# A change to a kernel

A Trainium2 kernel in raw Bass for eight cores. Each change is traced through the code before it is run; then its result is given, and at the end why.

## The inputs

From the reference program:

~~~python
D_MODEL = 1024
BATCH = 1
SEQ = 512
DEPTH = 1
MLA_HEADS = 8
MLA_Q_LORA = 256
MLA_KV_LORA = 128
MLA_NOPE = 64
MLA_ROPE = 32
MLA_V = 64
Q_BLOCK = 128
ROPE_THETA = 10000.0
SWA_HEADS = 8
SWA_KV_HEADS = 2
SWA_HD = 64
WINDOW = 128
BLOCK = 128
REL_BUCKETS = 32
REL_MAX_DIST = 128
MEM_LEN = 256
MEM_HEADS = 4
MEM_HD = 128
N_BRANCH = 3
D_FF = 4 * D_MODEL
EPS = 1e-6
IN_SIZES = (
    MLA_Q_LORA,
    MLA_KV_LORA + MLA_ROPE,
    SWA_HEADS * SWA_HD,
    SWA_KV_HEADS * SWA_HD,
    SWA_KV_HEADS * SWA_HD,
    MEM_HEADS * MEM_HD,
    N_BRANCH * D_MODEL,
)
IN_COLS = sum(IN_SIZES)
kernel_name = "hybrid_mla_swa_mem_gated_block"
_drawn_inputs = setup_inputs
def setup_inputs(seed: int = 0) -> dict:
    key = jax.random.key(seed)
    ks = jax.random.split(key, 24)
    def nrm(k, shape, scale):
        return jax.random.normal(k, shape, jnp.float32) * scale
    def gain(k, shape):
        return 1.0 + 0.02 * jax.random.normal(k, shape, jnp.float32)
    L, D = DEPTH, D_MODEL
    return {
        "x": nrm(ks[0], (BATCH, SEQ, D), 1.0),
        "mem": nrm(ks[1], (BATCH, MEM_LEN, D), 1.0),
        "rel_bias": nrm(ks[2], (REL_BUCKETS, SWA_HEADS), 0.5),
        "attn_norm": gain(ks[3], (L, D)),
        "mem_norm": gain(ks[4], (L, D)),
        "w_in": nrm(ks[5], (L, D, IN_COLS), D ** -0.5),
        "b_gate": nrm(ks[6], (L, N_BRANCH * D), 0.02),
        "mla_q_norm": gain(ks[7], (L, MLA_Q_LORA)),
        "w_uq": nrm(ks[8], (L, MLA_Q_LORA, MLA_HEADS * (MLA_NOPE + MLA_ROPE)), MLA_Q_LORA ** -0.5),
        "mla_kv_norm": gain(ks[9], (L, MLA_KV_LORA)),
        "w_ukv": nrm(ks[10], (L, MLA_KV_LORA, MLA_HEADS * (MLA_NOPE + MLA_V)), MLA_KV_LORA ** -0.5),
        "attn_sinks": nrm(ks[11], (L, SWA_HEADS), 0.5),
        "w_mem_kv": nrm(ks[12], (L, D, 2 * MEM_HEADS * MEM_HD), D ** -0.5),
        "w_o_mla": nrm(ks[13], (L, MLA_HEADS * MLA_V, D), (MLA_HEADS * MLA_V) ** -0.5),
        "w_o_swa": nrm(ks[14], (L, SWA_HEADS * SWA_HD, D), (SWA_HEADS * SWA_HD) ** -0.5),
        "w_o_mem": nrm(ks[15], (L, MEM_HEADS * MEM_HD, D), (MEM_HEADS * MEM_HD) ** -0.5),
        "w_out": nrm(ks[16], (L, D, D), D ** -0.5),
        "mlp_norm": gain(ks[17], (L, D)),
        "w_up": nrm(ks[18], (L, D, D_FF), D ** -0.5),
        "w_down": nrm(ks[19], (L, D_FF, D), D_FF ** -0.5),
        "final_norm": gain(ks[20], (D,)),
    }
def setup_inputs(seed=0):
    import zlib
    import numpy as np
    out = dict(_drawn_inputs(seed))
    spreads = {}
    factors = {'attn_norm': 8.0,
     'mem_norm': 8.0,
     'b_gate': 8.0,
     'mla_q_norm': 8.0,
     'mla_kv_norm': 8.0,
     'attn_sinks': 169.847,
     'mlp_norm': 9.898,
     'final_norm': 25.964}
    for name, (base, spread) in spreads.items():
        noise = np.random.default_rng([zlib.crc32(name.encode()), seed]).standard_normal(out[name].shape)
        drawn = base * np.exp(spread * noise) if base else spread * noise
        out[name] = __import__('jax').numpy.asarray(drawn.astype(out[name].dtype))
    for name, factor in factors.items():
        out[name] = (out[name] * factor).astype(out[name].dtype)
    return out
~~~

## The kernel

This version passes the check below. Parts that the changes do not touch are left out, as marked.

~~~python
from contextlib import ExitStack
import numpy as np
import concourse.bass as bass
from concourse import mybir
F32 = mybir.dt.float32
F32R = mybir.dt.float32r
ALU = mybir.AluOpType
ACT = mybir.ActivationFunctionType
AX_X = mybir.AxisListType.X
P = 128
CORES = 8
D, S, M, FF = 1024, 512, 256, 4096
TOK = S // CORES
KD = D // P
HALF = D // 2
EPS = 1e-6
NEG = -(2.0 ** 100)
HM, DM = 4, 128
HS, DS, GS = 8, 64, 2
RS = HS // GS
HA, NOPE, ROPE, DV = 8, 64, 32, 64
QL, KVL = 256, 128
BUCKETS, WINDOW = 32, 128
KT = S // P
KW = 3 * TOK
OWN = 2 * TOK
DIST = 256
COL_KV = QL
COL_QS = COL_KV + KVL + ROPE
COL_KS = COL_QS + HS * DS
COL_VS = COL_KS + GS * DS
COL_QM = COL_VS + GS * DS
COL_G = COL_QM + HM * DM
NKV = KVL + ROPE + 2 * GS * DS
MLA, SWA, MEM = range(3)
PANEL = 4 * D
SLOTS = 7
SPLIT = 3
HPANEL = PANEL // 2
GAP = D
PANELS = (["w_mk", "w_mv", "w_kv", "w_cq", ("w_q", 0), ("w_q", 1)]
# ... lines 42 to 47 left out
PANEL_AT = {name: n for n, name in enumerate(PANELS)}
MLP0 = PANEL_AT[("w_up", 0)]
WIDTH = {"w_cq": KD * QL}
KV_HALF = KD // 2 * NKV
PACED = len(PANELS) - 7
def slot(n):
    return n if n < 2 else (2, 3, 4, 5, 0, 1, 6)[(n - 2) % SLOTS]
def before(n):
    return [slot(m) for m in range(n)].count(slot(n))
WHOLE = slice(0, HALF)
LAST_COLS = [slice(0, 256), slice(256, HALF)]
PIECES = [[(0, 2 * D, [(0, WHOLE), (1, WHOLE)]), (2 * D, 4 * D, [(2, WHOLE), (3, WHOLE)])],
          [(k * D, k * D + D, [(k, WHOLE)]) for k in range(3)]
          + [(3 * D + HALF * n, 3 * D + HALF * n + HALF, [(3, cols)]) for n, cols in enumerate(LAST_COLS)]]
C_ID, C_TRI, C_KCOS, C_KSIN, C_QCOS, C_QSIN, C_PARTS, C_HALVES, C_END = np.cumsum(
    [0, P, TOK, KT * 16, KT * 16, 16, 16, 3, 2]).tolist()
GM = 32
G_ATTN, G_MEM, G_Q, G_KV, G_MLP, G_END = np.cumsum([0, KD, KD, 2, 1, KD]).tolist()
U_QN, U_QR, U_UK, U_UV, U_END = np.cumsum(
    [0, 2 * HA * NOPE, 2 * HA * ROPE, HA // 2 * KVL, HA * DV]).tolist()
def hybrid_layer(nc, a):
    with ExitStack() as ctx:
        place = [-(-nc.sbuf_base // 32) * 32]
        def sb(name, width, at=None, dt=F32):
            off = place[0] if at is None else at
            if at is None:
                place[0] += -(-4 * width // 32) * 32
                assert place[0] <= nc.sbuf_usable_end, (name, place[0])
            return nc.alloc_sbuf_tensor_at(name, [P, width], dt, offset=off)[:, :], off
        def sem(name):
            return ctx.enter_context(nc.semaphore(name))
        ring, ring_at = sb("ring", SLOTS * PANEL)
        x_at, sq_at = ring_at + 4 * (SLOTS - 1) * PANEL, ring_at + 4 * (SLOTS - 2) * PANEL
        xT = sb("xT", KD * S, x_at)[0].rearrange("p (k n) -> p k n", k=KD)
        sq_x = sb("sq_x", KD * S, sq_at)[0].rearrange("p (k n) -> p k n", k=KD)
        sq_m = sb("sq_m", KD * M, sq_at - 4 * PANEL)[0].rearrange("p (k n) -> p k n", k=KD)
        rows_sb, _ = sb("rows_sb", DIST)
        gm, gm_at = sb("gm", GM + KD * M)
        gains, mT_at = gm[:, 0:G_END], gm_at + 4 * GM
        mT = gm[:, GM:].rearrange("p (k n) -> p k n", k=KD)
# ... lines 88 to 94 left out
        late = [early_at]
        def over(name, width, dt=F32):
            off = late[0]
            late[0] += -(-4 * width // 32) * 32
            return sb(name, width, off, dt)[0], off
        tab, _ = sb("tab", C_END)
        rel, _ = sb("rel", HS)
        hot, _ = sb("hot", DIST)
        mla_mask, _ = sb("mla_mask", S)
        pair, _ = sb("pair", P)
        seen, _ = sb("seen", S, early_at)
        sinks, _ = sb("sinks", RS)
        w_mla, _ = sb("w_mla", U_END)
        vec, vec_at = sb("vec", HALF)
        vec_parts, _ = sb("vec_parts", HALF, vec_at, F32R)
        vec_hi, _ = sb("vec_hi", HALF, mT_at, F32R)
        by_half, _ = sb("by_half", P, None, F32R)
        ones, _ = sb("ones", P)
        neg_half, _ = sb("neg_half", 1)
        km_flat, km_at = sb("kmT", HM * M)
        kmT = km_flat.rearrange("p (h n) -> p h n", h=HM)
        vm_flat, _ = sb("vm", 2 * HM * DM)
        vm = vm_flat.rearrange("p (t n) -> p t n", t=2)
        rep_m, _ = sb("rep_m", M)
        own = sb("own", KD * TOK)[0].rearrange("p (k n) -> p k n", k=KD)
        x_own, _ = sb("x_own", HALF)
# ... lines 121 to 125 left out
        ckvT_lo, _ = sb("ckvT_lo", S, mT_at, F32R)
        kpe_hi, _ = sb("kpe_hi", S, mT_at + 4 * HALF, F32R)
        qpe_hi, _ = sb("qpe_hi", HA * TOK, mT_at + 4 * HALF * 2, F32R)
        qpeT = sb("qpeT", HA * TOK, mT_at + 4 * HALF * 3, F32R)[0].rearrange("p (j n) -> p j n", j=4)
        bias = sb("bias", RS * KW)[0].rearrange("p (r n) -> p r n", r=RS)
        qsm, merge_at = over("qsm", HALF)
        cq, _ = over("cq", P)
        cqT = over("cqT", 2 * TOK)[0].rearrange("p (k n) -> p k n", k=2)
# ... lines 134 to 139 left out
        p_swa = over("p_swa", RS * KW)[0].rearrange("p (r n) -> p r n", r=RS)
# ... lines 141 to 159 left out
        y, _ = over("y", HALF)
# ... lines 161 to 166 left out
        x1, _ = sb("x1", HALF, kpeT_at)
        fgain, _ = sb("fgain", HALF, p_mla_at + 4 * HALF)
        out_sb, _ = sb("out_sb", HALF, p_mla_at + 4 * HALF * 2)
        junk, _ = sb("junk", HALF, p_mla_at + 4 * HALF * 3)
        junk_kv, _ = sb("junk_kv", P)
# ... lines 172 to 174 left out
                        ("sum_s", RS), ("esnk", RS), ("tot_s", RS), ("inv_s", RS), ("mx_a", 4), ("neg_a", 4),
                        ("sum_a", 4), ("inv_a", 4), ("ss1", 2), ("rs1", 1), ("ss2", 2), ("rs2", 1)):
            st[name] = sb(name, n)[0]
        ident = tab[:, C_ID:C_ID + P]
        later = tab[:, C_TRI:C_TRI + TOK]
        def both(table, n, width):
            return table.rearrange("p (t n) -> p t n", n=16).unsqueeze(2).broadcast_to([width, n, 2, 16])
        def slot_of(name):
            n = slot(PANEL_AT[name])
            return ring[:, n * PANEL:(n + 1) * PANEL]
        ps = ctx.enter_context(nc.psum_tensor("ps", [P, 8 * 512], F32))
        def bank(n, lo=0, hi=512):
            return ps[:, 512 * n + lo:512 * n + hi]
        skew = nc.dram_tensor("skew", [HS, DIST], F32)
        slot_in = [sem(f"slot_in{n}") for n in range(SLOTS)]
        half_in = [sem(f"half_in{n}") for n in range(SLOTS)]
        last_in = [[sem(f"last_in{n}_{k}") for k in range(len(PIECES[n]))] for n in range(2)]
# ... lines 192 to 197 left out
        seen_ready, mask_step, pair_done = sem("seen_ready"), sem("mask_step"), sem("pair_done")
        half_q_ready = sem("half_q_ready")
        mem_in, x_in = [sem("mem_in0"), sem("mem_in1")], [sem("x_in0"), sem("x_in1")]
        tab_in, quarter_in, rel_in, late_in = sem("tab_in"), sem("quarter_in"), sem("rel_in"), sem("late_in")
        ones_set = sem("ones_set")
        rows_ready, rows_copied, rows_out, bias_in, bias_done = (
            sem("rows_ready"), sem("rows_copied"), sem("rows_out"), sem("bias_in"), sem("bias_done"))
        mrs_spread, xrs_spread = sem("mrs_spread"), sem("xrs_spread")
        msq_done, madd_done, mss_ready, mrs_step = (
            sem("msq_done"), sem("madd_done"), sem("mss_ready"), sem("mrs_step"))
# ... lines 208 to 243 left out
        def arrived(n):
            return slot_in[slot(n)], 16 * (before(n) + (slot(n) >= SPLIT))
        def arrived_too(n):
            return half_in[slot(n)], 16 * ([slot(m) for m in range(MLP0, n + 1)].count(slot(n)) + (slot(n) < 2 * SPLIT))
        def whole(name):
            return panel_used, PANEL_AT[name] + 1
        block = ctx.enter_context(nc.Block())
        @block.sync
        def _(sp):
            def load_half(n):
                src = a["w_mk_second"] if n == 1 else a[PANELS[n // 2]][n % 2]
                sp.dma_start(ring[:, HPANEL * n:HPANEL * n + src.shape[-1]], src).then_inc(half_in[n], 16)
            def landed_for(n, piece):
                if n == len(PANELS) - 2:
                    return (arrived_too(n - 2), arrived(n - 1))[piece]
                return (arrived_too(n - 2), (last_in[0][0], 16), (last_in[0][0], 16), (last_in[0][1], 16), (last_in[0][1], 16))[piece]
            def load(n, half_after=None):
                name = PANELS[n]
                if before(n):
                    sp.wait_ge(panel_used, max(m for m in range(n) if slot(m) == slot(n)) + 1)
                src = a[name] if isinstance(name, str) else a[name[0]][name[1]]
                width = WIDTH.get(name, PANEL) if n < MLP0 else PANEL // 2
                sp.dma_start(slot_of(name)[:, 0:width], (src if n < MLP0 else src[0])[:, 0:width]).then_inc(slot_in[slot(n)], 16)
                if half_after:
                    sp.wait_ge(*half_after)
                if n >= MLP0:
                    sp.dma_start(slot_of(name)[:, width:], src[1][:, 0:width]).then_inc(half_in[slot(n)], 16)
            middle = GM + KD * M // 2
            for j, at in enumerate((slice(0, middle), slice(middle, GM + KD * M))):
                sp.dma_start(gm[:, at], a[f"gm{j}"]).then_inc(mem_in[j], 16)
            for j, landed in enumerate((half_in[0], quarter_in)):
                at = slice(HPANEL // 2 * j, HPANEL // 2 * j + HPANEL // 2)
                sp.dma_start(ring[:, at], a["w_mk_first"][j]).then_inc(landed, 16)
            load_half(1)
            load_half(2)
            sp.dma_start(tab, a["tab"]).then_inc(tab_in, 16)
            load_half(3)
            for j in range(2):
                sp.dma_start(xT[:, 4 * j:4 * j + 4, :], a["xT"][j]).then_inc(x_in[j], 16)
            load_half(4)
            load_half(5)
            load(3)
            sp.dma_start(w_mla, a["w_mla"]).then_inc(late_in, 16)
            sp.wait_ge(ones_set, 2)
            for b in range(4):
                sp.dma_start(vec[32 * b:32 * b + 4, :], a["vec"][4 * b:4 * b + 4, :]).then_inc(vec_in, 16)
            sp.dma_start(sinks, a["sinks"]).then_inc(late_in, 16)
            sp.wait_ge(mss_ready, 1)
            load(4)
            sp.wait_ge(rows_out, 16)
            for g in range(GS):
                sp.dma_start(bias[TOK * g:TOK * g + TOK, :, :],
                             bass.AP(skew, RS * g * DIST, [[1, TOK], [DIST, RS], [1, KW]])).then_inc(bias_in, 16)
            load(6)
            sp.wait_ge(xss_ready, 1)
            load(5)
            load(7)
            sp.wait_ge(panel_used, SPLIT)
            for n in range(8, PACED):
                load(n)
            for n in range(PACED, len(PANELS) - 2):
                sp.wait_ge(*arrived_too(n - 2))
                load(n, arrived(n - 1))
            for n in (len(PANELS) - 2, len(PANELS) - 1):
                name = PANELS[n]
                sp.wait_ge(panel_used, n - SLOTS + 1)
                for piece, (lo, hi, parts) in enumerate(PIECES[n == len(PANELS) - 1]):
                    if n == len(PANELS) - 2:
                        src = a["w_down"][name[1]][piece][:, 0:HPANEL]
                    else:
                        src = a["w_last"][piece] if parts[0][1] == WHOLE else a["w_last_cols"][LAST_COLS.index(parts[0][1])]
                    sp.wait_ge(*landed_for(n, piece))
                    sp.dma_start(slot_of(name)[:, lo:hi], src).then_inc(last_in[n - len(PANELS)][piece], 16)
            sp.wait_ge(out_ready, 1)
            sp.dma_start(a["out"][:, 0:HALF // 2], out_sb[:, 0:HALF // 2]).then_inc(out_done, 16)
            sp.wait_ge(out_done, 32)
        @block.gpsimd
        def _(pool):
            pool.memset(ones, 1.0).then_inc(ones_set, 1)
            pool.memset(vec, 0.0).then_inc(ones_set, 1)
            def rsqrt(buf, step):
                rows, n = buf.shape
                pool.wait_ge(half_ready, 1)
                pool.wait_ge(step, 1)
                pool.tensor_tensor(buf, buf, neg_half[0:rows, :].broadcast_to([rows, n]), ALU.pow).then_inc(step, 1)
            rsqrt(st["rs_m"], mrs_step)
            rsqrt(st["rs_x"], xrs_step)
            rsqrt(st["rs_kv"], kvrs_step)
            rsqrt(st["rs_q"], cqrs_step)
            rsqrt(st["rs1"], rs1_step)
            rsqrt(st["rs2"], rs2_step)
        @block.tensor
        def _(pe):
            def panel(name):
                pe.wait_ge(*arrived(PANEL_AT[name]))
                return slot_of(name)
            def dense(acc, name, act_of, first, last, ks=range(4)):
                w = panel(name).rearrange("p (k n) -> p k n", k=4)
                for k in ks:
                    if k == 2 and PANEL_AT[name] >= MLP0:
                        pe.wait_ge(*arrived_too(PANEL_AT[name]))
                    for half in range(2):
                        ins = pe.matmul(acc[TOK * half:TOK * half + TOK, :], act_of(k),
                                        w[:, k, HALF * half:HALF * half + HALF],
                                        start=first and k == 0, stop=last and k == 3)
                if 3 in ks:
                    ins.then_inc(panel_used, 1)
            def last_dense(acc, n, act_of):
                final = n == len(PANELS) - 1
                for piece, (lo, hi, parts) in enumerate(PIECES[final]):
                    pe.wait_ge(last_in[final][piece], 16)
                    w = slot_of(PANELS[n])[:, lo:hi].rearrange("p (k f n) -> p k f n", k=len(parts), f=2)
                    for at, (k, cols) in enumerate(parts):
                        for half in range(2):
                            ins = pe.matmul(acc[TOK * half:TOK * half + TOK, cols], act_of(k), w[:, at, half, :],
                                            start=False, stop=final and cols == LAST_COLS[-1])
                ins.then_inc(panel_used, 1)
            def mm3(dst, l_hi, l_lo, r_hi, r_lo, first, last):
                pe.matmul(dst, l_hi, r_hi, start=first, stop=False)
                pe.matmul(dst, l_lo, r_hi, start=False, stop=False)
                return pe.matmul(dst, l_hi, r_lo, start=False, stop=last)
            def split_half(n, k, blocks):
                width = HPANEL if n < 4 else KV_HALF
                if k % (blocks // 2) == 0:
                    pe.wait_ge(wlo_done, 2 * n + 1 + k // (blocks // 2))
                return [buf[:, 0:width].rearrange("p (k n) -> p k n", k=blocks)[:, k, :]
                        for buf in (w_hi[n % 2], w_lo[n])]
            def vector(acc, b, last):
                at = slice(32 * b, 32 * b + 4)
                return pe.matmul(acc, by_half[at, :], vec_parts[at, :], start=True, stop=last)
            def gate_half(b, j, n, ks=range(4)):
                if j == 0:
                    vector(bank(n), b, False)
                dense(bank(n), ("w_gate", 2 * b + j), lambda k: own[:, 4 * j + k, :], False, j == 1, ks)
            def square_sums(n, sq, tiles):
                for t in range(tiles):
                    last = pe.matmul(bank(n, 2 * t, 2 * t + 2), sq[:, 0, P * t:P * t + P], ones[:, 0:2], start=True, stop=True)
                return last
            def spread(dst, rstd, eye):
                return pe.matmul(dst, rstd.broadcast_to([rstd.shape[0], P]), eye, start=True, stop=True)
            pe.wait_ge(ones_set, 2)
            for _ in range(20):
                pe.matmul(bank(0, 0, P), ones, ones, start=True, stop=True)
            pe.wait_ge(rel_in, 48)
            pe.matmul(bank(7), ones[0:1, :], seen[0:1, :], start=True, stop=True).then_inc(seen_ready, 1)
            pe.matmul(bank(6, 0, DIST)[0:HS, :], rel[0:BUCKETS + 1, :], hot[0:BUCKETS + 1, :],
                      start=True, stop=True).then_inc(rows_ready, 1)
            for _ in range(20):
                pe.matmul(bank(0, 0, P), ones, ones, start=True, stop=True)
            for n in range(2):
                for i in range(2):
                    for k in range(KD):
# ... lines 396 to 405 left out
            for n in range(2, 4):
# ... lines 407 to 412 left out
                        last = mm3(bank(4 + t), m_hi[:, kk, at], m_lo[:, kk, at], w_h, w_l, kk == 0, kk == KD - 1)
                last.then_inc([half_used, panel_used][n - 2], 1)
                if n == 2:
                    pe.wait_ge(tab_in, 16)
                    pe.wait_ge(mrs_step, 2)
                    for t in range(2):
                        last = spread(bank(0, P * t, P * t + P), st["rs_m"][:, t:t + 1], ident)
# ... lines 420 to 424 left out
                half, c = divmod(k, 4)
                last = pe.transpose(bank(1 - half, P * c, P * c + P)[0:TOK, :], own[:, k, :], ident)
            last.then_inc(own_turned, 1)
            pe.wait_ge(rows_copied, 1)
            pe.wait_ge(mask_step, 1)
            for n in range(4, 2 * SPLIT):
                for t in range(KT):
# ... lines 432 to 434 left out
                    if n == 5 and t == 0:
                        pe.wait_ge(km_copied, 2)
                        pe.wait_ge(xadd_done, 3)
                        square_sums(3, sq_x, KT).then_inc(xss_ready, 1)
                    if n == 5 and t == 2:
                        pe.wait_ge(xrs_step, 2)
                        spread(bank(3, 256, 256 + TOK), st["rs_x"][0:TOK, 1:2],
                               ident[0:TOK, 0:TOK]).then_inc(xrs_spread, 1)
                    for k in range(4):
                        w_h, w_l = split_half(n, k, 4) if t == 0 else [
# ... lines 445 to 544 left out
            SCORE_BANK = [2, 5, 0, 1]
            def mla_scores(j0):
                for j in (j0, j0 + 1):
                    q_hi, q_lo = [q[:, j, :, :].rearrange("p e n -> p (e n)") for q in (qaT_hi, qaT_lo)]
                    mm3(bank(SCORE_BANK[j]), q_hi, q_lo, ckvT_hi, ckvT_lo, True, False)
                    pe.matmul(bank(SCORE_BANK[j]), qpeT[:, j, :], kpeT, start=False, stop=True).then_inc(sa_ready, 1)
# ... lines 551 to 577 left out
            def window_out(g, e):
                return bank(7, 256 + P * g, 256 + P * g + P)[DS * e:DS * e + DS, :].rearrange("p (r n) -> p r n", r=2)
# ... lines 580 to 588 left out
            PT_BANK = [6, 3, 2, 7]
            def turn_mla(j):
                pe.wait_ge(pa_done, j + 1)
                for t in range(KT):
                    last = pe.transpose(bank(PT_BANK[j], P * t, P * t + P), p_mla[:, j, P * t:P * t + P], ident)
                last.then_inc(pta_ready, 1)
# ... lines 595 to 614 left out
            def turn(src, banks, cs, ready):
                for c in cs:
                    ins = pe.transpose(bank(banks[c // 2], P * (c % 2), P * (c % 2) + P), src[:, P * c:P * c + P], ident)
                ins.then_inc(ready, 1)
# ... lines 619 to 648 left out
            def turn_up(i):
                pe.wait_ge(relu_done, i + 1)
                if i >= 2:
                    pe.wait_ge(ut_done, i - 1)
                for c in range(4):
                    last = pe.transpose(bank(2 + i % 2, P * c, P * c + P), u[i % 2][:, P * c:P * c + P], ident)
                last.then_inc(ut_ready, 1)
            def down(i, j):
                pe.wait_ge(ut_done, i + 1)
                at = slice(TOK * j, TOK * j + TOK)
                if i < 3:
                    dense(bank(6), ("w_down", 2 * i + j), lambda k: uT[i][:, k, at], False, False)
                else:
                    last_dense(bank(6), len(PANELS) - 2 + j, lambda k: uT[i][:, k, at])
# ... lines 663 to 682 left out
        def _(act):
            act.dma_start(rel[0:BUCKETS + 1, :], a["rel"]).then_inc(rel_in, 16)
            act.dma_start(seen[0:1, :], a["seen"]).then_inc(rel_in, 16)
            act.dma_start(hot[0:BUCKETS + 1, :], a["hot"]).then_inc(rel_in, 16)
            def split_w(n, pieces=(0, 1)):
                width = (HPANEL if n < 4 else KV_HALF) // 2
                act.wait_ge(half_in[n], 16)
                if n >= 2:
                    act.wait_ge([half_used, panel_used][n % 2], n // 2)
                for p in pieces:
                    if n == 0 and p == 1:
                        act.wait_ge(quarter_in, 16)
                    act.activation(w_hi[n % 2][:, width * p:width * p + width],
                                   ring[:, HPANEL * n + width * p:HPANEL * n + width * p + width],
                                   ACT.Copy).then_inc(whi_done, 1)
            act.wait_ge(ones_set, 1)
            act.activation(neg_half, ones[:, 0:1], ACT.Copy, scale=-0.5).then_inc(half_ready, 1)
            for j in range(2):
                act.wait_ge(mem_in[j], 16)
# ... lines 702 to 705 left out
            split_w(1)
            for j in range(2):
                act.activation(sq_m[:, 4 * j:4 * j + 4, :], mT[:, 4 * j:4 * j + 4, :], ACT.Square).then_inc(msq_done, 1)
            act.wait_ge(rows_ready, 1)
            act.activation(rows_sb[0:HS, :], bank(6, 0, DIST)[0:HS, :], ACT.Copy).then_inc(rows_copied, 1)
            act.wait_ge(rows_copied, 1)
            act.dma_start(skew.ap(), rows_sb[0:HS, :]).then_inc(rows_out, 16)
            split_w(2)
            split_w(3)
            def square_x(j):
                act.wait_ge(x_in[j // 2], 16)
                act.activation(sq_x[:, 2 * j:2 * j + 2, :], xT[:, 2 * j:2 * j + 2, :], ACT.Square).then_inc(xsq_done, 1)
            def raise_x(j):
                for k in range(4 * j, 4 * j + 4):
                    act.activation(x_hi[:, k, :], xT[:, k, :], ACT.Copy,
                                   scale=gains[:, G_ATTN + k:G_ATTN + k + 1]).then_inc(xhi_done, 1)
# ... lines 722 to 729 left out
            for half in range(2):
                act.activation(x_own[TOK * half:TOK * half + TOK, :], bank(1 - half)[0:TOK, :], ACT.Copy).then_inc(own_kept, 1)
            split_w(5)
            act.wait_ge(*whole("w_mv"))
            act.wait_ge(vec_in, 16 * 4)
            act.activation(vec_hi, vec, ACT.Copy).then_inc(rowhi_done, 1)
            act.wait_ge(mrs_step, 2)
            for t in range(2):
                act.activation(vm[:, t, :], bank(4 + t), ACT.Copy, scale=st["rs_m"][:, t:t + 1]).then_inc(vm_copied, 1)
            KV_BANK = [6, 7, 0, 1]
# ... lines 740 to 757 left out
            def tanh(b, n):
                act.wait_ge(*whole(("w_gate", 2 * b + 1)))
                act.activation(gate[b], bank(n), ACT.Tanh, scale=0.5).then_inc(gate_done, 1)
# ... lines 761 to 787 left out
            def exp_mla(j):
                act.wait_ge(nega_done, j + 1)
                act.activation(p_mla[:, j, :], p_mla[:, j, :], ACT.Exp, bias=st["neg_a"][:, j:j + 1],
                               accum_out=st["sum_a"][:, j:j + 1]).then_inc(expa_done, 1)
# ... lines 792 to 803 left out
            PT_BANK = [6, 3, 2, 7]
# ... lines 805 to 830 left out
        def _(dve):
# ... lines 832 to 834 left out
            def mean(dst, src, width, step):
                dve.tensor_scalar(dst, src, 1.0 / width, EPS, ALU.mult, ALU.add).then_inc(step, 1)
            def bits(ap):
                return ap.bitcast(F32)
            def split_w(n, pieces=(0, 1)):
                width = (HPANEL if n < 4 else KV_HALF) // 2
                for p in pieces:
                    at = slice(width * p, width * p + width)
                    dve.wait_ge(whi_done, 2 * n + p + 1)
                    dve.tensor_tensor(w_lo[n][:, at], ring[:, HPANEL * n + width * p:HPANEL * n + width * p + width],
                                      bits(w_hi[n % 2][:, at]), ALU.subtract).then_inc(wlo_done, 1)
            def copy_km(j):
                dve.wait_ge(*(whole("w_mk") if j else (half_used, 1)))
                dve.tensor_tensor(kmT[:, 2 * j:2 * j + 2, :], bank(2 + j).rearrange("p (h n) -> p h n", h=2),
                                  rep_m.unsqueeze(1).broadcast_to([P, 2, M]), ALU.mult).then_inc(km_copied, 1)
            def fold(sq, step):
                for n, blocks in enumerate((4, 2, 1)):
                    if n:
                        dve.wait_ge(step, n)
                    dve.tensor_tensor(sq[:, 0:blocks, :], sq[:, 0:blocks, :], sq[:, blocks:2 * blocks, :],
                                      ALU.add).then_inc(step, 1)
            for j in range(2):
                for k in range(4 * j, 4 * j + 4):
# ... lines 858 to 860 left out
                split_w(0, (j,))
            split_w(1)
            dve.wait_ge(seen_ready, 1)
            dve.tensor_copy(mla_mask, bank(7)).then_inc(mask_step, 1)
            dve.wait_ge(msq_done, 2)
            fold(sq_m, madd_done)
            split_w(2)
            dve.wait_ge(tab_in, 16)
            dve.wait_ge(mask_step, 1)
            own_keys = mla_mask[:, OWN:OWN + TOK]
            dve.tensor_tensor(own_keys, own_keys, later, ALU.add).then_inc(mask_step, 1)
            dve.wait_ge(ones_set, 2)
            dve.tensor_tensor(pair.rearrange("p (f n) -> p f n", f=2), ident[:, 0:TOK].unsqueeze(1).broadcast_to([P, 2, TOK]),
                              ident[:, TOK:P].unsqueeze(1).broadcast_to([P, 2, TOK]), ALU.add).then_inc(pair_done, 1)
            for half in range(2):
                at = slice(TOK * half, TOK * half + TOK)
# ... lines 877 to 881 left out
            def split_x(j):
                ks = slice(4 * j, 4 * j + 4)
                dve.wait_ge(x_in[j], 16)
                dve.tensor_copy(own[:, ks, :], xT[:, ks, OWN + TOK - 1:OWN - 1:-1]).then_inc(own_step, 1)
                dve.wait_ge(own_step, j + 1)
                dve.wait_ge(xsq_done, 2 * j + 2)
                for k in range(4 * j, 4 * j + 4):
                    dve.wait_ge(xhi_done, k + 1)
                    dve.scalar_tensor_tensor(x_lo[:, k, :], xT[:, k, :], gains[:, G_ATTN + k:G_ATTN + k + 1],
                                             bits(x_hi[:, k, :]), ALU.mult, ALU.subtract).then_inc(xlo_done, 1)
# ... lines 892 to 904 left out
                              ALU.mult).then_inc(own_step, 2)
            dve.wait_ge(xss_ready, 1)
            mean(st["rs_x"], bank(3, 0, 2 * KT)[:, 0::2], D, xrs_step)
            dve.wait_ge(xrs_spread, 1)
            dve.wait_ge(own_step, 4)
            dve.tensor_tensor(own, own, bank(3, 256, 256 + TOK)[:, ::-1].unsqueeze(1).broadcast_to([P, KD, TOK]),
                              ALU.mult).then_inc(own_step, 2)
            def parts(dst, src, hi, n):
                return dve.scalar_tensor_tensor(dst, bits(hi), tab[:, C_PARTS + n:C_PARTS + n + 1], src, ALU.mult, ALU.add)
            dve.wait_ge(rowhi_done, 1)
            parts(vec_parts, vec, vec_hi, 0).then_inc(rowlo_done, 1)
            dve.wait_ge(bias_in, 32)
            dve.tensor_tensor(bias[:, :, 0:OWN], bias[:, :, 0:OWN],
                              mla_mask[:, 0:OWN].unsqueeze(1).broadcast_to([P, RS, OWN]),
                              ALU.add).then_inc(bias_done, 1)
            KV_BANK = [6, 7, 0, 1]
            for t in range(KT):
                dve.wait_ge(*(whole("w_kv") if t == KT - 1 else (kv_ready, t + 1)))
                if t < 2:
                    rows = P if t == 0 else TOK
                    dve.tensor_scalar(kvs[0:rows, t, :], bank(KV_BANK[t], KVL + ROPE, NKV)[0:rows, :],
                                      st["rs_x"][0:rows, t:t + 1], None, ALU.mult).then_inc(kvs_done, 1)
                dve.tensor_scalar(kr[:, t, :, :].rearrange("p f n -> p (f n)"), bank(KV_BANK[t], KVL, KVL + ROPE),
                                  st["rs_x"][:, t:t + 1], None, ALU.mult).then_inc(kr_copied, 1)
            dve.wait_ge(kvsq_done, KT)
            mean(st["rs_kv"], st["ss_kv"], KVL, kvrs_step)
            def rotate(buf, b_cos, b_sin, cos, sin, dst, step):
                def like(part):
                    rows, n, copies, _, width = dst.shape
                    return part.unsqueeze(2).broadcast_to([rows, n, copies, width])
                dve.tensor_tensor(b_cos, buf, cos, ALU.mult).then_inc(step, 1)
                dve.tensor_tensor(b_sin, buf, sin, ALU.mult).then_inc(step, 1)
                dve.wait_ge(step, 2)
                dve.tensor_tensor(dst[..., 0, :], like(b_cos[:, :, 0, :]), like(b_sin[:, :, 1, :]),
                                  ALU.subtract).then_inc(step, 1)
                dve.tensor_tensor(dst[..., 1, :], like(b_cos[:, :, 1, :]), like(b_sin[:, :, 0, :]),
                                  ALU.add).then_inc(step, 1)
            dve.wait_ge(kr_copied, KT)
            rotate(kr, kr_cos, kr_sin, both(tab[:, C_KCOS:C_KSIN], KT, P), both(tab[:, C_KSIN:C_QCOS], KT, P),
                   kr4, kr_step)
            dve.wait_ge(kvrs_step, 2)
            dve.tensor_tensor(ckv, ckv, st["rs_kv"].unsqueeze(2).broadcast_to([P, KT, KVL]), ALU.mult).then_inc(ckv_done, 1)
            dve.wait_ge(half_q_ready, 1)
            mean(st["rs_q"], bank(2, 256, 257), QL, cqrs_step)
            dve.wait_ge(*whole(("w_q", 1)))
            dve.tensor_copy(qsm, bank(3)).then_inc(q_copied, 1)
            dve.wait_ge(qt_ready, 1)
            dve.tensor_copy(qmT.rearrange("p i n -> p (i n)"), bank(6, 0, 256)).then_inc(qmt_done, 1)
            dve.wait_ge(qt_ready, 3)
            dve.tensor_tensor(cqT, bank(2, 0, P).rearrange("p (k n) -> p k n", k=2),
                              gains[:, G_Q:G_Q + 2].unsqueeze(2).broadcast_to([P, 2, TOK]), ALU.mult).then_inc(cqt_done, 1)
            dve.wait_ge(sm_ready, 1)
            dve.tensor_reduce(st["mx_m"], bank(2).rearrange("p (i n) -> p i n", i=2), AX_X, ALU.max).then_inc(mstep, 1)
            dve.wait_ge(mstep, 1)
            dve.tensor_scalar(st["neg_m"], st["mx_m"], -DM ** -0.5, None, ALU.mult).then_inc(mstep, 1)
            dve.wait_ge(ss_ready, 1)
            dve.wait_ge(bias_done, 1)
            for n in range(2):
                dve.scalar_tensor_tensor(p_swa[:, 2 * n:2 * n + 2, :].rearrange("p r n -> p (r n)"), bank(n, 0, 2 * KW),
                                         DS ** -0.5, bias[:, 2 * n:2 * n + 2, :].rearrange("p r n -> p (r n)"),
                                         ALU.mult, ALU.add).then_inc(ss_added, 1)
            dve.wait_ge(ss_added, 2)
            dve.tensor_reduce(st["mx_s"], p_swa, AX_X, ALU.max).then_inc(sw_step, 1)
            dve.wait_ge(sw_step, 1)
            dve.wait_ge(late_in, 16 * 2)
            dve.tensor_tensor(st["top_s"], st["mx_s"], sinks, ALU.max).then_inc(sw_step, 1)
            dve.wait_ge(sw_step, 2)
            dve.tensor_scalar(st["neg_s"], st["top_s"], -1.0, None, ALU.mult).then_inc(sw_step, 1)
            dve.tensor_tensor(st["snk"], sinks, st["top_s"], ALU.subtract).then_inc(sw_step, 1)
            dve.wait_ge(qn_done, 1)
            dve.tensor_copy(qr[0:TOK].rearrange("p h f n -> p (h f n)"), bank(3, 256, 512)[0:TOK, :]).then_inc(qr_copied, 1)
            dve.wait_ge(qr_copied, 1)
            def every(table):
                return table.unsqueeze(1).unsqueeze(1).broadcast_to([TOK, HA, 2, 16])
# ... lines 979 to 1003 left out
            SCORE_BANK = [2, 5, 0, 1]
            def scores_mla(j):
                dve.wait_ge(sa_ready, j + 1)
                if j == 0:
                    dve.wait_ge(mask_step, 2)
                dve.scalar_tensor_tensor(p_mla[:, j, :], bank(SCORE_BANK[j]), (NOPE + ROPE) ** -0.5, mla_mask,
                                         ALU.mult, ALU.add).then_inc(sa_added, 1)
                dve.wait_ge(sa_added, j + 1)
                dve.tensor_reduce(st["mx_a"][:, j:j + 1], p_mla[:, j, :], AX_X, ALU.max).then_inc(mxa_done, 1)
                dve.wait_ge(mxa_done, j + 1)
                dve.tensor_scalar(st["neg_a"][:, j:j + 1], st["mx_a"][:, j:j + 1], -1.0, None, ALU.mult).then_inc(nega_done, 1)
            def probs_mla(j):
                dve.wait_ge(expa_done, j + 1)
                dve.reciprocal(st["inv_a"][:, j:j + 1], st["sum_a"][:, j:j + 1]).then_inc(inva_done, 1)
                dve.wait_ge(inva_done, j + 1)
                dve.tensor_scalar(p_mla[:, j, :], p_mla[:, j, :], st["inv_a"][:, j:j + 1], None, ALU.mult).then_inc(pa_done, 1)
# ... lines 1020 to 1069 left out
                                         ALU.mult, ALU.mult).then_inc(out_ready, 1)
def tables(core):
    tab = np.zeros((P, C_END), np.float32)
    tab[:, C_ID:C_ID + P] = np.eye(P)
    row = np.arange(P)
    first = TOK * core - OWN
    key = first + np.arange(S)
    query = first + OWN + TOK - 1 - row % TOK
    pos = key % S
    tab[:, C_TRI:C_TRI + TOK] = np.where(query[:, None] >= key[None, OWN:KW], 0.0, NEG)
    inv = (1.0 / (np.float32(10000.0) ** (np.arange(0, ROPE, 2, dtype=np.float32) / ROPE))).astype(np.float32)
    ang = np.arange(S, dtype=np.float32)[:, None] * inv[None, :]
    cos, sin = np.cos(ang), np.sin(ang)
    tab[:, C_KCOS:C_KSIN] = cos[pos].reshape(KT, P, 16).transpose(1, 0, 2).reshape(P, -1)
    tab[:, C_KSIN:C_QCOS] = sin[pos].reshape(KT, P, 16).transpose(1, 0, 2).reshape(P, -1)
    tab[:, C_QCOS:C_QSIN], tab[:, C_QSIN:C_PARTS] = cos[query], sin[query]
    for n, low in enumerate((row % 32 // 2 == 1, row // 64 == 1, row // 32 % 2 == 1)):
        tab[:, C_PARTS + n] = np.where(low, -1.0, 0.0)
    for half in range(2):
        tab[:, C_HALVES + half] = row % 2 == half
    return tab
def buckets():
    d = KW - 1 - np.arange(DIST)
    exact = BUCKETS // 2
    n = np.maximum(d, 1).astype(np.float32)
    large = exact + (np.log(n / exact) / np.float32(np.log(WINDOW / exact)) * (BUCKETS - exact)).astype(np.int32)
    bucket = np.where(d < exact, np.maximum(d, 0), np.minimum(large, BUCKETS - 1))
    hot = bucket[None, :] == np.arange(BUCKETS)[:, None]
    return np.concatenate([hot, np.where((d >= 0) & (d < WINDOW), 0.0, NEG)[None, :]]).astype(np.float32)
def panels(w):
    k, n = w.shape
    return np.ascontiguousarray(w.reshape(k // 512, 4, P, n).transpose(0, 2, 1, 3)).reshape(k // 512, P, 4 * n)
def blocks(w):
    k, n = w.shape
    return np.ascontiguousarray(w.reshape(k // P, P, n).transpose(1, 0, 2)).reshape(P, -1)
def parted(w, n):
    return np.ascontiguousarray(w.reshape(*w.shape[:-1], n, -1).swapaxes(-3, -2))
def spaced(w):
    return np.concatenate([w, np.zeros((*w.shape[:-1], GAP), np.float32)], -1)
def kernel(**inputs):
# ... lines 1110 to 1126 left out
    shared = {
# ... lines 1128 to 1145 left out
        "vec": np.tile(np.concatenate([i["b_gate"][0].reshape(3, 1, 2, HALF), i["final_norm"].reshape(1, 1, 2, HALF)]),
# ... lines 1147 to 1155 left out
    arrays = {name: nc.dram_tensor(name, v.shape, F32, kind="ExternalInput").ap() for name, v in maps[0].items()}
    arrays["out"] = nc.dram_tensor("out", (P, HALF), F32, kind="ExternalOutput").ap()
# ... lines 1158 to 1162 left out
~~~

## The check

Each version is built for the chip and then run in the instruction-level simulator with its race detector on. The run must end, and the outputs must be finite and agree with the reference within bounds. A version can fail by a data race, a semaphore race, a deadlock, NaN or inf, wrong values, a read of memory that it has not written, or a refusal by the build. The simulator fills memory that was never written with NaN and refuses most reads of bytes that still belong to an earlier tile. The race detector takes semaphore waits and drains, with what follows from them, as order. Queue order serves between TensorE's matmuls and transposes, except in the row-tile case below; on another engine it does not order a compute instruction's write after an earlier compute instruction's read, whatever the distance. It also counts as data races, when nothing orders them, two engines on one PSUM bank and 32-partition quadrant, reads included; two matmuls from different row tiles of one tiling mode into one bank and quadrant; and two Pool instructions in which different Q7 cores both read or both write the same 16 partitions, the cores being counted from each operand's start partition. A wait on an engine's compute instruction covers its earlier compute instructions. Most reads of SBUF or PSUM bytes last written under another tensor's name are refused, padding included.

## Change 1, to the kernel above

~~~diff
--- before.py
+++ after.py
@@ -59,8 +59,9 @@
 PIECES = [[(0, 2 * D, [(0, WHOLE), (1, WHOLE)]), (2 * D, 4 * D, [(2, WHOLE), (3, WHOLE)])],
           [(k * D, k * D + D, [(k, WHOLE)]) for k in range(3)]
           + [(3 * D + HALF * n, 3 * D + HALF * n + HALF, [(3, cols)]) for n, cols in enumerate(LAST_COLS)]]
-C_ID, C_TRI, C_KCOS, C_KSIN, C_QCOS, C_QSIN, C_PARTS, C_HALVES, C_END = np.cumsum(
-    [0, P, TOK, KT * 16, KT * 16, 16, 16, 3, 2]).tolist()
+C_KCOS, C_KSIN, C_QCOS, C_QSIN, C_PARTS, C_HALVES, C_MOVE, C_END = np.cumsum(
+    [0, KT * 16, KT * 16, 16, 16, 3, 2, 5]).tolist()
+WIDE = 3 * TOK + 31
 GM = 32
 G_ATTN, G_MEM, G_Q, G_KV, G_MLP, G_END = np.cumsum([0, KD, KD, 2, 1, KD]).tolist()
 U_QN, U_QR, U_UK, U_UV, U_END = np.cumsum(
@@ -81,7 +82,6 @@
         xT = sb("xT", KD * S, x_at)[0].rearrange("p (k n) -> p k n", k=KD)
         sq_x = sb("sq_x", KD * S, sq_at)[0].rearrange("p (k n) -> p k n", k=KD)
         sq_m = sb("sq_m", KD * M, sq_at - 4 * PANEL)[0].rearrange("p (k n) -> p k n", k=KD)
-        rows_sb, _ = sb("rows_sb", DIST)
         gm, gm_at = sb("gm", GM + KD * M)
         gains, mT_at = gm[:, 0:G_END], gm_at + 4 * GM
         mT = gm[:, GM:].rearrange("p (k n) -> p k n", k=KD)
@@ -98,6 +98,7 @@
             late[0] += -(-4 * width // 32) * 32
             return sb(name, width, off, dt)[0], off
         tab, _ = sb("tab", C_END)
+        eye, _ = sb("eye", P + TOK)
         rel, _ = sb("rel", HS)
         hot, _ = sb("hot", DIST)
         mla_mask, _ = sb("mla_mask", S)
@@ -127,7 +128,7 @@
         kpe_hi, _ = sb("kpe_hi", S, mT_at + 4 * HALF, F32R)
         qpe_hi, _ = sb("qpe_hi", HA * TOK, mT_at + 4 * HALF * 2, F32R)
         qpeT = sb("qpeT", HA * TOK, mT_at + 4 * HALF * 3, F32R)[0].rearrange("p (j n) -> p j n", j=4)
-        bias = sb("bias", RS * KW)[0].rearrange("p (r n) -> p r n", r=RS)
+        bias = sb("bias", RS * WIDE)[0].rearrange("p (r n) -> p r n", r=RS)
         qsm, merge_at = over("qsm", HALF)
         cq, _ = over("cq", P)
         cqT = over("cqT", 2 * TOK)[0].rearrange("p (k n) -> p k n", k=2)
@@ -175,8 +176,8 @@
                         ("sum_s", RS), ("esnk", RS), ("tot_s", RS), ("inv_s", RS), ("mx_a", 4), ("neg_a", 4),
                         ("sum_a", 4), ("inv_a", 4), ("ss1", 2), ("rs1", 1), ("ss2", 2), ("rs2", 1)):
             st[name] = sb(name, n)[0]
-        ident = tab[:, C_ID:C_ID + P]
-        later = tab[:, C_TRI:C_TRI + TOK]
+        ident = eye[:, 0:P]
+        later = eye[:, P:P + TOK]
         def both(table, n, width):
             return table.rearrange("p (t n) -> p t n", n=16).unsqueeze(2).broadcast_to([width, n, 2, 16])
         def slot_of(name):
@@ -185,7 +186,6 @@
         ps = ctx.enter_context(nc.psum_tensor("ps", [P, 8 * 512], F32))
         def bank(n, lo=0, hi=512):
             return ps[:, 512 * n + lo:512 * n + hi]
-        skew = nc.dram_tensor("skew", [HS, DIST], F32)
         slot_in = [sem(f"slot_in{n}") for n in range(SLOTS)]
         half_in = [sem(f"half_in{n}") for n in range(SLOTS)]
         last_in = [[sem(f"last_in{n}_{k}") for k in range(len(PIECES[n]))] for n in range(2)]
@@ -200,8 +200,9 @@
         mem_in, x_in = [sem("mem_in0"), sem("mem_in1")], [sem("x_in0"), sem("x_in1")]
         tab_in, quarter_in, rel_in, late_in = sem("tab_in"), sem("quarter_in"), sem("rel_in"), sem("late_in")
         ones_set = sem("ones_set")
-        rows_ready, rows_copied, rows_out, bias_in, bias_done = (
-            sem("rows_ready"), sem("rows_copied"), sem("rows_out"), sem("bias_in"), sem("bias_done"))
+        rows_ready, rows_copied, shift_step, bias_done = (
+            sem("rows_ready"), sem("rows_copied"), sem("shift_step"), sem("bias_done"))
+        eye_done = sem("eye_done")
         mrs_spread, xrs_spread = sem("mrs_spread"), sem("xrs_spread")
         msq_done, madd_done, mss_ready, mrs_step = (
             sem("msq_done"), sem("madd_done"), sem("mss_ready"), sem("mrs_step"))
@@ -284,20 +285,16 @@
             load_half(5)
             load(3)
             sp.dma_start(w_mla, a["w_mla"]).then_inc(late_in, 16)
-            sp.wait_ge(ones_set, 2)
+            sp.wait_ge(eye_done, 3)
             for b in range(4):
                 sp.dma_start(vec[32 * b:32 * b + 4, :], a["vec"][4 * b:4 * b + 4, :]).then_inc(vec_in, 16)
             sp.dma_start(sinks, a["sinks"]).then_inc(late_in, 16)
             sp.wait_ge(mss_ready, 1)
             load(4)
-            sp.wait_ge(rows_out, 16)
-            for g in range(GS):
-                sp.dma_start(bias[TOK * g:TOK * g + TOK, :, :],
-                             bass.AP(skew, RS * g * DIST, [[1, TOK], [DIST, RS], [1, KW]])).then_inc(bias_in, 16)
             load(6)
+            load(7)
             sp.wait_ge(xss_ready, 1)
             load(5)
-            load(7)
             sp.wait_ge(panel_used, SPLIT)
             for n in range(8, PACED):
                 load(n)
@@ -321,6 +318,14 @@
         def _(pool):
             pool.memset(ones, 1.0).then_inc(ones_set, 1)
             pool.memset(vec, 0.0).then_inc(ones_set, 1)
+            pool.wait_ge(ones_set, 2)
+            pool.affine_select(eye[:, 0:P], ones, [[-1, P]], ALU.is_equal, 0.0, base=0,
+                               channel_multiplier=1).then_inc(eye_done, 1)
+            for half in range(2):
+                at = slice(TOK * half, TOK * half + TOK)
+                pool.wait_ge(eye_done, half + 1)
+                pool.affine_select(eye[at, P:P + TOK], vec[at, 0:TOK], [[-1, TOK]], ALU.is_ge, NEG, base=TOK - 1,
+                                   channel_multiplier=-1).then_inc(eye_done, 1)
             def rsqrt(buf, step):
                 rows, n = buf.shape
                 pool.wait_ge(half_ready, 1)
@@ -385,11 +390,14 @@
             for _ in range(20):
                 pe.matmul(bank(0, 0, P), ones, ones, start=True, stop=True)
             pe.wait_ge(rel_in, 48)
-            pe.matmul(bank(7), ones[0:1, :], seen[0:1, :], start=True, stop=True).then_inc(seen_ready, 1)
-            pe.matmul(bank(6, 0, DIST)[0:HS, :], rel[0:BUCKETS + 1, :], hot[0:BUCKETS + 1, :],
-                      start=True, stop=True).then_inc(rows_ready, 1)
-            for _ in range(20):
-                pe.matmul(bank(0, 0, P), ones, ones, start=True, stop=True)
+            pe.matmul(bank(1), ones[0:1, :], seen[0:1, :], start=True, stop=True).then_inc(seen_ready, 1)
+            for r in range(RS):
+                for q in range(4):
+                    head = RS * (q // 2) + r
+                    last = pe.matmul(bank(6 + r // 2, 256 * (r % 2), 256 * (r % 2) + WIDE)[32 * q:32 * q + 32, :],
+                                     rel[0:BUCKETS + 1, head:head + 1].broadcast_to([BUCKETS + 1, 32]),
+                                     hot[0:BUCKETS + 1, 32 * (q % 2):32 * (q % 2) + WIDE], start=True, stop=True)
+            last.then_inc(rows_ready, 1)
             for n in range(2):
                 for i in range(2):
                     for k in range(KD):
@@ -413,7 +421,7 @@
                         last = mm3(bank(4 + t), m_hi[:, kk, at], m_lo[:, kk, at], w_h, w_l, kk == 0, kk == KD - 1)
                 last.then_inc([half_used, panel_used][n - 2], 1)
                 if n == 2:
-                    pe.wait_ge(tab_in, 16)
+                    pe.wait_ge(eye_done, 3)
                     pe.wait_ge(mrs_step, 2)
                     for t in range(2):
                         last = spread(bank(0, P * t, P * t + P), st["rs_m"][:, t:t + 1], ident)
@@ -425,7 +433,7 @@
                 half, c = divmod(k, 4)
                 last = pe.transpose(bank(1 - half, P * c, P * c + P)[0:TOK, :], own[:, k, :], ident)
             last.then_inc(own_turned, 1)
-            pe.wait_ge(rows_copied, 1)
+            pe.wait_ge(rows_copied, 2)
             pe.wait_ge(mask_step, 1)
             for n in range(4, 2 * SPLIT):
                 for t in range(KT):
@@ -706,11 +714,11 @@
             split_w(1)
             for j in range(2):
                 act.activation(sq_m[:, 4 * j:4 * j + 4, :], mT[:, 4 * j:4 * j + 4, :], ACT.Square).then_inc(msq_done, 1)
+            split_w(2)
             act.wait_ge(rows_ready, 1)
-            act.activation(rows_sb[0:HS, :], bank(6, 0, DIST)[0:HS, :], ACT.Copy).then_inc(rows_copied, 1)
-            act.wait_ge(rows_copied, 1)
-            act.dma_start(skew.ap(), rows_sb[0:HS, :]).then_inc(rows_out, 16)
-            split_w(2)
+            for n in range(2):
+                act.activation(bias[:, 2 * n:2 * n + 2, :], bank(6 + n).rearrange("p (r n) -> p r n", r=2)[:, :, 0:WIDE],
+                               ACT.Copy).then_inc(rows_copied, 1)
             split_w(3)
             def square_x(j):
                 act.wait_ge(x_in[j // 2], 16)
@@ -861,11 +869,12 @@
                 split_w(0, (j,))
             split_w(1)
             dve.wait_ge(seen_ready, 1)
-            dve.tensor_copy(mla_mask, bank(7)).then_inc(mask_step, 1)
+            dve.tensor_copy(mla_mask, bank(1)).then_inc(mask_step, 1)
             dve.wait_ge(msq_done, 2)
             fold(sq_m, madd_done)
             split_w(2)
             dve.wait_ge(tab_in, 16)
+            dve.wait_ge(eye_done, 3)
             dve.wait_ge(mask_step, 1)
             own_keys = mla_mask[:, OWN:OWN + TOK]
             dve.tensor_tensor(own_keys, own_keys, later, ALU.add).then_inc(mask_step, 1)
@@ -905,6 +914,15 @@
                               ALU.mult).then_inc(own_step, 2)
             dve.wait_ge(xss_ready, 1)
             mean(st["rs_x"], bank(3, 0, 2 * KT)[:, 0::2], D, xrs_step)
+            def shift(n):
+                by, width = 16 >> n, KW + (16 >> n) - 1
+                dve.wait_ge(*((shift_step, n) if n else (rows_copied, 2)))
+                dve.copy_predicated(bias[:, :, 0:width],
+                                    tab[:, C_MOVE + n:C_MOVE + n + 1].bitcast(mybir.dt.uint32).unsqueeze(1)
+                                    .broadcast_to([P, RS, width]),
+                                    bias[:, :, by:by + width]).then_inc(shift_step, 1)
+            shift(0)
+            shift(1)
             dve.wait_ge(xrs_spread, 1)
             dve.wait_ge(own_step, 4)
             dve.tensor_tensor(own, own, bank(3, 256, 256 + TOK)[:, ::-1].unsqueeze(1).broadcast_to([P, KD, TOK]),
@@ -913,10 +931,6 @@
                 return dve.scalar_tensor_tensor(dst, bits(hi), tab[:, C_PARTS + n:C_PARTS + n + 1], src, ALU.mult, ALU.add)
             dve.wait_ge(rowhi_done, 1)
             parts(vec_parts, vec, vec_hi, 0).then_inc(rowlo_done, 1)
-            dve.wait_ge(bias_in, 32)
-            dve.tensor_tensor(bias[:, :, 0:OWN], bias[:, :, 0:OWN],
-                              mla_mask[:, 0:OWN].unsqueeze(1).broadcast_to([P, RS, OWN]),
-                              ALU.add).then_inc(bias_done, 1)
             KV_BANK = [6, 7, 0, 1]
             for t in range(KT):
                 dve.wait_ge(*(whole("w_kv") if t == KT - 1 else (kv_ready, t + 1)))
@@ -946,8 +960,15 @@
             dve.tensor_tensor(ckv, ckv, st["rs_kv"].unsqueeze(2).broadcast_to([P, KT, KVL]), ALU.mult).then_inc(ckv_done, 1)
             dve.wait_ge(half_q_ready, 1)
             mean(st["rs_q"], bank(2, 256, 257), QL, cqrs_step)
+            shift(2)
+            shift(3)
             dve.wait_ge(*whole(("w_q", 1)))
             dve.tensor_copy(qsm, bank(3)).then_inc(q_copied, 1)
+            shift(4)
+            dve.wait_ge(shift_step, 5)
+            dve.tensor_tensor(bias[:, :, 0:OWN], bias[:, :, 0:OWN],
+                              mla_mask[:, 0:OWN].unsqueeze(1).broadcast_to([P, RS, OWN]),
+                              ALU.add).then_inc(bias_done, 1)
             dve.wait_ge(qt_ready, 1)
             dve.tensor_copy(qmT.rearrange("p i n -> p (i n)"), bank(6, 0, 256)).then_inc(qmt_done, 1)
             dve.wait_ge(qt_ready, 3)
@@ -960,8 +981,8 @@
             dve.wait_ge(ss_ready, 1)
             dve.wait_ge(bias_done, 1)
             for n in range(2):
-                dve.scalar_tensor_tensor(p_swa[:, 2 * n:2 * n + 2, :].rearrange("p r n -> p (r n)"), bank(n, 0, 2 * KW),
-                                         DS ** -0.5, bias[:, 2 * n:2 * n + 2, :].rearrange("p r n -> p (r n)"),
+                dve.scalar_tensor_tensor(p_swa[:, 2 * n:2 * n + 2, :], bank(n, 0, 2 * KW).rearrange("p (r n) -> p r n", r=2),
+                                         DS ** -0.5, bias[:, 2 * n:2 * n + 2, 0:KW],
                                          ALU.mult, ALU.add).then_inc(ss_added, 1)
             dve.wait_ge(ss_added, 2)
             dve.tensor_reduce(st["mx_s"], p_swa, AX_X, ALU.max).then_inc(sw_step, 1)
@@ -1070,13 +1091,11 @@
                                          ALU.mult, ALU.mult).then_inc(out_ready, 1)
 def tables(core):
     tab = np.zeros((P, C_END), np.float32)
-    tab[:, C_ID:C_ID + P] = np.eye(P)
     row = np.arange(P)
     first = TOK * core - OWN
     key = first + np.arange(S)
     query = first + OWN + TOK - 1 - row % TOK
     pos = key % S
-    tab[:, C_TRI:C_TRI + TOK] = np.where(query[:, None] >= key[None, OWN:KW], 0.0, NEG)
     inv = (1.0 / (np.float32(10000.0) ** (np.arange(0, ROPE, 2, dtype=np.float32) / ROPE))).astype(np.float32)
     ang = np.arange(S, dtype=np.float32)[:, None] * inv[None, :]
     cos, sin = np.cos(ang), np.sin(ang)
@@ -1087,6 +1106,8 @@
         tab[:, C_PARTS + n] = np.where(low, -1.0, 0.0)
     for half in range(2):
         tab[:, C_HALVES + half] = row % 2 == half
+    for n in range(5):
+        tab[:, C_MOVE + n] = row % 32 & 16 >> n != 0
     return tab
 def buckets():
     d = KW - 1 - np.arange(DIST)
~~~

### Trace

1. Hunks in order.
   - Table columns: identity and triangle leave `tab`, five `C_MOVE` columns enter; `WIDE` = 223.
   - SBUF: `rows_sb` goes, `eye` (192 columns) comes, `bias` rows widen from 192 to 223; `ident` and `later` now view `eye`.
   - DRAM `skew`, `rows_out` and `bias_in` go; `shift_step` and `eye_done` come.
   - SP: the `vec` DMAs wait on `eye_done` 3, the bias DMAs go, `load(7)` moves ahead of the `xss_ready` wait.
   - Pool: three `affine_select` instructions.
   - PE: seen mask to bank 1, 16 bias matmuls into banks 6 and 7, warm-ups removed, waits on `eye_done` 3 and `rows_copied` 2.
   - ACT: `split_w(2)` moves up; two copies from PSUM to `bias`.
   - DVE: mask copy from bank 1, five `shift` calls, bias add moved, scores use 3-D views.
   - Host: `tables` drops two tables and writes `C_MOVE`.

2. Columns and space. The eight names get 0, 64, 128, 144, 160, 163, 165, 170, and the slices in `tables` fit them. `tab` goes from 1440 to 704 padded bytes, `eye` adds 768, `bias` goes from 3072 to 3584, `rows_sb` frees 1024. The net is 480 bytes less.

3. Pool's `eye`. `affine_select(eye[:, 0:P], ones, [[-1, P]], is_equal, 0.0, base=0, channel_multiplier=1)` keeps 1.0 where p - j = 0: the identity. The halves keep 0 where 63 - p - j >= 0, else `NEG`. The old table had `query >= key`, that is 63 - row % 64 >= j. With the channel counted from the operand's start the two agree, and running the same base per half fits that; the Trainium skill does not say how this instruction counts it. The inputs `ones` and `vec` are memset and waited for by `ones_set` 2.

4. Q7 cores: does the second half, starting at partition 64, conflict? Core 0 then serves 64 to 79, which core 4 served in the memset and in the identity. `wait_ge(eye_done, half + 1)` gives 1 then 2, and `ones_set` 2 covers the memsets. The Trainium skill's GPSIMD page demands such a completion wait where a Pool instruction reads partitions that a different core wrote in the preceding Pool instruction. The next Pool instruction, `rsqrt(st["rs_m"])`, has only `half_ready` and `mrs_step` waits. Its first increment is DVE's mean, which needs square sums after `fold(sq_m, madd_done)`. Every DVE line from that fold to the `eye_done` 3 wait is printed and none is the mean, so the mean follows the wait. Thus `mrs_step` >= 1 carries the order from all three selects.

5. Readers of `eye` and the overwrite of `vec`. PE waits for `eye_done` 3 before the first `ident` spread, DVE before `later` and `pair`. SP waits for 3 before its DMA into `vec`, so Pool's reads of zeros are finished. DVE still waits for `tab_in` before its table columns, in front of every `shift`.

6. Bias matmuls. For r = 0, q = 0: head 0, bank 6 columns 0 to 222, partitions 0 to 31, hot columns 0 to 222. Middle, r = 1, q = 2: head 5, columns 256 to 478, partitions 64 to 95. Last, r = 3, q = 3: head 7, bank 7 columns 256 to 478, partitions 96 to 127, hot columns 32 to 254. All lie inside 256 and one bank. Stationary is 33 by 32, moving is 33 by 223, both start at row 0. Output starts 0, 32, 64, 96 are the column tile positions on the skill's TensorE page. A second `start=True` in a quadrant clears bits but not data, and neither group accumulates further. All sixteen use one row tile, so no row tile conflict arises.

7. Banks. Bank 1 gets the seen mask; DVE copies it and later waits on `mask_step` 1. The next printed PE writes to bank 1 transpose `own`, which DVE makes in `split_x` after that wait. The guarding lines near 420 are partly left out, but they must wait for `own` to read it. Were the memory square sums in bank 1, they would follow `fold`, which follows the copy. Bank 0 holds only warm-ups then. Banks 6 and 7 are read by ACT, and PE waits for `rows_copied` 2 before the n = 4 block whose outputs go there. The copies read columns 0 to 222 of each 256, all four quadrants written, and fill all of `bias`.

8. Is there a cycle on ACT? `split_w(2)` waits for `half_used` 1, from PE's n = 0 matmuls, which among the splits need `split_w(0)` only. PE's bias matmuls precede them and need `rel_in` 48, issued at ACT's start. The copies then precede `split_w(3)`, which PE's n = 3 needs. No cycle.

9. Shifts. Original row i of a group read rows[head, i + c]. New start is 32 * (q % 2) + c, and row % 32 must be added. Python groups `row % 32 & 16 >> n != 0` as ((row % 32) & (16 >> n)) != 0, so 1.0 marks the set bit; as uint32 that is nonzero. n = 0: move 16, width 207, reads to 223 = `WIDE`. n = 1: move 8, width 199, reads to 207. n = 2: 195, reads to 199. n = 4: 192, reads to 193. Each reads exactly what the previous step made valid. Row 95 takes 32 + 31 = 63, as before.

10. Does the overlap in `copy_predicated` corrupt data? Source sits above destination, so an ascending pass reads each value before overwriting it. The skill's VectorE page warns of the split in 2-port modes; those need a single tensor source, while this has a mask stream as well as data. Both inputs start in partition 0, so the quadrant rule holds. The mask is 4-byte with zero steps, a legal operand shape.

11. Order of shifts. `shift(0)` waits for `rows_copied` 2, the others for `shift_step` n, and the add for 5. Only DVE increments it, so no wait is ambiguous. `bias_done` 1 guards the score instruction, now [P, 2, 192] on all three operands with one PSUM input.

12. `load(7)`. slot(7) = 1, used earlier by panel 1, so it waits for `panel_used` 2, after PE's n = 3 and the splits that fed it. `sq_x` lies in slot 5 and `xT` in slot 6, so neither is touched. `load(5)` still waits for `xss_ready`. PE reaches 2 without any later SP load; `arrived(7)` remains `slot_in[1]` at 16.

13. Weighing. No fault is found. The riskiest access is the in-place overlapped `copy_predicated`, closed by its upward source, the widths that shrink by step, and the `shift_step` waits; the Pool core change after the second half is closed by DVE's `eye_done` 3 wait. The forecast is a pass, with some doubt about channel counting and builder handling of the new instructions.

Verdict before the run: it passes the check (chance of passing: 85 in 100).

### Result

The version passed the check. It also gave the right result on a Trainium2 chip.

## Why change 1 passed

A near version failed with a data race:

~~~text
RaceCondition: Serialization hazard (Pool instruction with Q7 core 4 reading SBUF partitions 64-79 then Pool instruction with Q7 core 0 reading SBUF partitions 64-79): the earlier instruction is Pool instruction #8 and engine Pool is only synchronized with Pool instructions through #6 when the current instruction issues; two Q7 cores both reading, or both writing, the same 16 SBUF partitions at the same time can corrupt data and hang the Pool engine (seen on trn2 hardware). Make the Pool engine wait for the earlier instruction's completion before it issues the current one.
Earlier instruction:
[cut]
~~~

From that version to this one:

~~~diff
--- before.py
+++ after.py
@@ -286,5 +286,5 @@
             load(3)
             sp.dma_start(w_mla, a["w_mla"]).then_inc(late_in, 16)
-            sp.wait_ge(ones_set, 2)
+            sp.wait_ge(eye_done, 3)
             for b in range(4):
                 sp.dma_start(vec[32 * b:32 * b + 4, :], a["vec"][4 * b:4 * b + 4, :]).then_inc(vec_in, 16)
@@ -324,4 +324,5 @@
             for half in range(2):
                 at = slice(TOK * half, TOK * half + TOK)
+                pool.wait_ge(eye_done, half + 1)
                 pool.affine_select(eye[at, P:P + TOK], vec[at, 0:TOK], [[-1, TOK]], ALU.is_ge, NEG, base=TOK - 1,
                                    channel_multiplier=-1).then_inc(eye_done, 1)
~~~

The place where the change could most easily have broken is Pool's new run of `affine_select` instructions. The identity select covers all partitions from 0. The second half's select writes `eye[at, P:P + TOK]` and reads `vec[at, 0:TOK]` from partition 64. Q7 cores are counted from the operand's start partition, a settled fact, so core 0 then serves partitions 64 to 79, which core 4 serves in a select that starts at 0. By the GPSIMD page, consecutive Pool instructions are no barrier between the cores.

`pool.wait_ge(eye_done, half + 1)` closes this: values 1 and 2 mean that the earlier selects have completed.

The near version lacks that line, and its message names exactly this pair of accesses: core 4, then core 0, both reading partitions 64-79, with Pool synchronized only through instruction #6. The earlier instruction, #8, is the identity select: the memsets read no SBUF, and the half at 0 uses only partitions 0 to 63. Instruction #6 would then be the `vec` memset, which `ones_set` 2 covers.

The near version also had SP wait only for `ones_set` 2 before its DMA into `vec`, although the selects read zeros there. `sp.wait_ge(eye_done, 3)` orders that overwrite; the message shown reports only the Pool hazard, so no run here shows that fault alone.

The trace in hindsight. The forecast was right. Step 4 decided it: it names core 0 against core 4 on 64 to 79 and the wait that separates them. Step 5 closes the `vec` overwrite.

The space count of step 2 holds: the old end is 128 + 64 + 64 + 64 + 16 + 16 + 3 + 2 = 357 columns, 1428 bytes, padded to 1440; the new 170 columns are 680, padded to 704. The 768 and 1024 hold too, and four `bias` rows of 223 give 892 columns, 3568 bytes, padded to 3584, so the net of 480 less stands.

Step 9 is false in "Row 95 takes 32 + 31 = 63": row 95 lies in q = 2, whose `hot` slice starts at 32 * (2 % 2) = 0, so it takes 0 + 31 = 31, which is also what the old bias DMA gave it. Rows 63 and 127 are the ones that take 63. The code is right for all of them, so the verdict is not affected.

Step 7 rested partly on left-out lines. The pass settles, for the simulator and this chip run, the doubts over channel counting and the overlapped `copy_predicated`.

To carry over. When a change adds Pool instructions whose operands start at different partitions, count the Q7 cores from each operand's start and require a completion wait, direct or through another engine, or a drain wherever two different cores both read, or both write, the same 16 partitions. Check also that a DMA overwriting such an instruction's input waits for its completion.
